# Two-layer hybrid block: windowed attention, convolution, state-space scan, gated merge, feed-forward

A Trainium2 kernel in Tile, and a series of changes to it. Each change is traced through the code, then its result is given.

Each of the two layers multiplies its input, scaled by the norm's weights, by streamed weight chunks on PE, with every operand split into a high and a low `float32r` part and three matmuls per product. The main line runs the input products, the convolution, the gated branches and the feed-forward network, with results in the four `mm` banks of PSUM, except the key and value products `pkv`, which go to `aux`. Two generators, `attention_layer` and `ssm_layer`, are advanced by one step after each main unit through `aside()`, and `ATT_AT`, `ATT_LAG` and `SSM_AT` say which block or octet moves at which step; they work in the four `aux` banks. Most SBUF tiles share the tag `u2` with 60 slots. Tile derives all semaphores from the order in which the code reads and writes tiles, so that order decides which data a reader sees.

## The inputs

The reference program's inputs, by name, type and shape:

~~~text
x: float32 [1, 512, 1024]
norm_mix: float32 [2, 1024]
w_in: float32 [2, 1024, 5888]
b_gate: float32 [2, 3072]
attn_sinks: float32 [2, 8]
w_attn_o: float32 [2, 512, 1024]
conv_w: float32 [2, 3, 512]
w_conv_o: float32 [2, 512, 1024]
ssm_a_re: float32 [2, 32, 64]
ssm_a_im: float32 [2, 32, 64]
ssm_b_re: float32 [2, 32, 64, 16]
ssm_b_im: float32 [2, 32, 64, 16]
ssm_c_re: float32 [2, 32, 16, 64]
ssm_c_im: float32 [2, 32, 16, 64]
ssm_d: float32 [2, 512]
ssm_log_dt: float32 [2, 32]
w_ssm_glu: float32 [2, 512, 512]
w_ssm_o: float32 [2, 512, 1024]
w_mix_o: float32 [2, 1024, 1024]
norm_ffn: float32 [2, 1024]
w_ffn_in: float32 [2, 1024, 5632]
w_ffn_out: float32 [2, 2816, 1024]
norm_final: float32 [1024]
~~~

## The kernel

This version passes the check below.

~~~python
from contextlib import ExitStack
import numpy as np
import concourse.bass as bass
import concourse.tile as tile
from concourse import mybir
from concourse._compat import with_exitstack
F32 = mybir.dt.float32
F32R = mybir.dt.float32r
I32 = mybir.dt.int32
AF = mybir.ActivationFunctionType
ALU = mybir.AluOpType
PSUM = bass.MemoryType.PSUM
P = 128
D = 1024
S = 512
DEPTH = 2
KT = D // P
NH = 8
NKV = 2
HD = 64
NB = S // P
ROT = 16
HALF = ROT // 2
THETA = 500000.0
CW = 512
GRP = 16
NSTATE = 64
TJ = 8
NCK = S // TJ
FFN = 2816
NFT = FFN // P
EPS = 1e-6
SSM_AT = [(0, 1, 13, 15, 17, 18, 21, 29), (14, 15, 17, 19, 21, 22, 25, 30), (18, 19, 21, 23, 25, 26, 29, 31), (22, 23, 25, 27, 29, 30, 33, 34)]
ATT_AT, ATT_LAG = (0, 1, 3, 5, 7), 4
FGROUPS = [(0, 8), (8, 16), (16, 22)]
OFF_K, OFF_V, OFF_CB, OFF_CC, OFF_CX, OFF_U, OFF_G = 512, 640, 768, 1280, 1792, 2304, 2816
V_NM, V_NF, V_BG, V_CW, V_SD, V_SK, V_LEN = 0, 8, 16, 40, 52, 56, 64
V_FIN = DEPTH * V_LEN
V_ALL = V_FIN + 8
@with_exitstack
def hybrid_kernel(ctx, tc, xin, wst, vec, ssp, ssb, cst, out):
    nc = tc.nc
    V, A, T = nc.vector, nc.scalar, nc.tensor
    cp = ctx.enter_context(tc.tile_pool(name="cp", bufs=1))
    wp = ctx.enter_context(tc.tile_pool(name="wp", bufs=3))
    up = ctx.enter_context(tc.tile_pool(name="up", bufs=1))
    ap = ctx.enter_context(tc.tile_pool(name="ap", bufs=1))
    sp = ctx.enter_context(tc.tile_pool(name="sp", bufs=2))
    ps = ctx.enter_context(tc.tile_pool(name="ps", bufs=1, space=PSUM))
    NU2 = 60
    NWP, NRAW, AHEAD = 3, 2, 2
    def u2(shape, dt=F32, name="u2"):
        return up.tile(shape, dt, tag="u2", bufs=NU2, name=name)
    def mmps(shape, name):
        return ps.tile(shape, F32, tag="mm", bufs=4, name=name)
    def auxps(shape, name):
        return ps.tile(shape, F32, tag="aux", bufs=4, name=name)
    def small(shape, name, dt=F32, bufs=2):
        return sp.tile(shape, dt, tag=name, bufs=bufs, name=name)
    vecs = cp.tile([P, V_ALL], F32, name="vecs")
    nc.scalar.dma_start(vecs, vec)
    csts = cp.tile([P, 4 * P + NB * ROT + GRP], F32, name="csts")
    mask = csts[:, 0 : 3 * P]
    ident = csts[:, 3 * P : 4 * P]
    rope = csts[:, 4 * P : 4 * P + NB * ROT].rearrange("p (n two e) -> p n two e", n=NB, two=2)
    same_h = csts[:, 4 * P + NB * ROT :]
    ones = cp.tile([P, P], F32, name="ones")
    nc.gpsimd.memset(ones, 1.0)
    sizes = []
    for l in range(DEPTH):
        sizes += [1024] * 22
        for b in range(3):
            sizes += [1024] * KT + [S] * 12 if b == 2 else [1024] * 2 + [S, 1024] * 6 + [S] * 2
        sizes += [1024] * KT
        for f0, f1 in FGROUPS:
            sizes += [1024] * (2 * (f1 - f0)) + [(f1 - f0) * P] * KT
    ready = []
    loaded = [0]
    def load_chunk(queue=nc.sync):
        i = loaded[0]
        if i == len(sizes):
            return
        loaded[0] += 1
        n = sizes[i]
        raw = wp.tile([P, 1024], F32, tag="raw", bufs=NRAW, name="raw")
        queue.dma_start(raw[:, :n], wst[i, :, :n])
        hi = wp.tile([P, 1024], F32R, tag="whi", bufs=NWP, name="whi")
        lo = wp.tile([P, 1024], F32R, tag="wlo", bufs=NWP, name="wlo")
        A.copy(hi[:, :n], raw[:, :n])
        V.tensor_tensor(out=lo[:, :n], in0=raw[:, :n], in1=hi[:, :n].bitcast(F32), op=ALU.subtract)
        ready.append((hi, lo))
    def chunk():
        while len(ready) <= AHEAD and loaded[0] < len(sizes):
            load_chunk()
        return ready.pop(0)
    between = []
    def flush():
        while between:
            between.pop(0)()
    def mm3(o, w, x, start, stop, mixed=False):
        (wh, wl), (xh, xl) = w, x
        for i, (a, b) in enumerate(((wh, xh), (wh, xl), (wl, xh))):
            T.matmul(o, a, b, start=start and i == 0, stop=stop and i == 2)
            if mixed and between:
                between.pop(0)()
    def gemm(o, w, kcols, xs):
        n = len(xs)
        for k in range(n):
            c = kcols(k)
            mm3(o, (w[0][:, c], w[1][:, c]), xs[k], k == 0, k == n - 1, mixed=True)
    def split(src, scale, shape=(P, S), hi=None, lo=None):
        if hi is None:
            hi, lo = u2(list(shape), F32R, "hi"), u2(list(shape), F32R, "lo")
        if scale is None:
            A.copy(hi, src)
            V.tensor_tensor(out=lo, in0=src, in1=hi.bitcast(F32), op=ALU.subtract)
        else:
            A.activation(hi, src, AF.Copy, scale=scale)
            V.scalar_tensor_tensor(
                out=lo, in0=src, scalar=scale, in1=hi.bitcast(F32), op0=ALU.mult, op1=ALU.subtract
            )
        return hi, lo
    def norm_accumulate(x, k, ssum):
        sq = u2([P, S], F32, "sq")
        A.activation(sq, x, AF.Square)
        if k == 0:
            return sq
        V.tensor_tensor(out=ssum, in0=ssum, in1=sq, op=ALU.add)
        return ssum
    def norm_steps(ssum, want_r2, got):
        pm = auxps([P, NB], "pm")
        for i in range(NB):
            T.matmul(pm[:, i : i + 1], ssum[:, i * P : (i + 1) * P], ones[:, 0:1], start=True, stop=True)
        ms = small([P, NB], "n_ms")
        V.tensor_scalar(out=ms, in0=pm, scalar1=1.0 / D, scalar2=EPS, op0=ALU.mult, op1=ALU.add)
        hs = small([P, NB], "n_hs")
        V.tensor_scalar(out=hs, in0=ms, scalar1=-0.5, scalar2=None, op0=ALU.mult)
        half = small([P, NB], "n_half", I32)
        V.tensor_scalar(out=half, in0=ms.bitcast(I32), scalar1=1, scalar2=None, op0=ALU.logical_shift_right)
        y0 = small([P, NB], "n_y0", I32)
        V.tensor_scalar(out=y0, in0=half, scalar1=-1.0, scalar2=float(0x5F3759DF), op0=ALU.mult, op1=ALU.add)
        y = y0.bitcast(F32)
        for it in range(3):
            t = small([P, NB], f"n_t{it}")
            V.tensor_tensor(out=t, in0=y, in1=y, op=ALU.mult)
            V.tensor_tensor(out=t, in0=t, in1=hs, op=ALU.mult)
            yn = small([P, NB], f"n_y{it + 1}")
            V.scalar_tensor_tensor(out=yn, in0=t, scalar=1.5, in1=y, op0=ALU.add, op1=ALU.mult)
            y = yn
        dg = u2([P, NB, P], F32, "dg")
        for i in range(NB):
            V.tensor_scalar(out=dg[:, i], in0=ident, scalar1=y[:, i : i + 1], scalar2=None, op0=ALU.mult)
        yield
        pr = auxps([P, S], "pr")
        T.matmul(pr, ones, dg.rearrange("p n q -> p (n q)"), start=True, stop=True)
        rb = ap.tile([P, S], F32, tag="rb", bufs=2, name="rb")
        A.copy(rb, pr)
        r2 = None
        if want_r2:
            r2 = ap.tile([P, S], F32, tag="r2", bufs=1, name="r2")
            V.tensor_tensor(out=r2, in0=rb, in1=rb, op=ALU.mult)
        got += [y, rb, r2]
        yield
    def vcol(l, base, i):
        return vecs[:, l * V_LEN + base + i : l * V_LEN + base + i + 1]
    def ts(out, in0, s1, s2, o0, o1=None):
        if s2 is None:
            V.tensor_scalar(out=out, in0=in0, scalar1=s1, scalar2=None, op0=o0)
        else:
            V.tensor_scalar(out=out, in0=in0, scalar1=s1, scalar2=s2, op0=o0, op1=o1)
        return out
    def tt(out, a, b, op):
        V.tensor_tensor(out=out, in0=a, in1=b, op=op)
        return out
    def stt(out, a, s, b, o0, o1):
        V.scalar_tensor_tensor(out=out, in0=a, scalar=s, in1=b, op0=o0, op1=o1)
        return out
    KC = lambda k: slice(k * P, (k + 1) * P)
    load_chunk(nc.scalar)
    xt = [u2([P, S], F32, "x") for _ in range(KT)]
    for k in range(KT):
        nc.sync.dma_start(xt[k], xin[:, k])
    xg = [split(xt[k], vcol(0, V_NM, k)) for k in range(KT)]
    nc.sync.dma_start(csts, cst)
    def u_products(ssum):
        pus, got = [], []
        norm = norm_steps(ssum, True, got)
        for o in range(4):
            w = chunk()
            pu = mmps([P, S], "pu")
            gemm(pu, w, KC, xg)
            pus.append(pu)
            if 1 <= o <= 2:
                next(norm)
        return pus, got
    ssum = None
    for k in range(KT):
        ssum = norm_accumulate(xt[k], k, ssum)
    pus, rs_ = u_products(ssum)
    NQ = 16
    LQ = DEPTH * NQ
    sspt = cp.tile([P, 3, LQ], F32, name="sspt")
    nc.scalar.dma_start(sspt, ssp)
    hb = cp.tile([P, DEPTH, 24], F32, name="hb")
    sink8 = cp.tile([P, DEPTH, NH], F32, name="sink8")
    for l in range(DEPTH):
        ts(sink8[:, l], vecs[:, l * V_LEN + V_SK : l * V_LEN + V_SK + NH], 8.0, None, ALU.mult)
        ts(hb[:, l], vecs[:, l * V_LEN + V_BG : l * V_LEN + V_BG + 24], 0.5, None, ALU.mult)
    _n = [0]
    def tiny(dt=F32, shape=(P, LQ)):
        _n[0] += 1
        return cp.tile(list(shape), dt, name=f"ssm_c{_n[0]}")
    def tmp(dt=F32, shape=(P, LQ)):
        return sp.tile(list(shape), dt, tag="ssm_tmp", bufs=8, name="ssm_tmp")
    MAGIC = 12582912.0
    def round_of(x, factor):
        k = tmp()
        ts(k, x, factor, MAGIC, ALU.mult, ALU.add)
        k2 = tmp()
        ts(k2, k, MAGIC, None, ALU.subtract)
        return k2
    def exp_of(x0):
        x = ts(tmp(), x0, -87.0, 88.0, ALU.max, ALU.min)
        k = round_of(x, 1.4426950408889634)
        f = stt(tmp(), k, -0.693359375, x, ALU.mult, ALU.add)
        f = stt(tmp(), k, 2.12194440e-4, f, ALU.mult, ALU.add)
        p = ts(tmp(), f, 1.0 / 5040, None, ALU.mult)
        q = tmp()
        for c in (1.0 / 720, 1.0 / 120, 1.0 / 24, 1.0 / 6, 0.5, 1.0):
            stt(q, p, c, f, ALU.add, ALU.mult)
            p, q = q, p
        e = ts(q, k, 127.0, 8388608.0, ALU.add, ALU.mult)
        ei = sp.tile([P, LQ], I32, tag="ssm_ei", bufs=1, name="ssm_ei")
        V.tensor_copy(ei, e)
        o = tiny()
        stt(o, p, 1.0, ei.bitcast(F32), ALU.add, ALU.mult)
        return o
    def sincos_of(y):
        k = round_of(y, 1.0 / (2 * np.pi))
        c1 = 6.28125
        c2 = 0.0019350051879882812
        c3 = 2 * np.pi - c1 - c2
        r = stt(tmp(), k, -c1, y, ALU.mult, ALU.add)
        r = stt(tmp(), k, -c2, r, ALU.mult, ALU.add)
        r = stt(tmp(), k, -c3, r, ALU.mult, ALU.add)
        h = ts(tmp(), r, 0.5, None, ALU.mult)
        h2 = tt(tmp(), h, h, ALU.mult)
        fact = [1.0]
        for i in range(1, 15):
            fact.append(fact[-1] * i)
        def poly(n0):
            cs = [(-1) ** i / fact[2 * i + n0] for i in range(7)]
            p = ts(tmp(), h2, cs[6], None, ALU.mult)
            for i in range(5, 0, -1):
                p = stt(tmp(), p, cs[i], h2, ALU.add, ALU.mult)
            return p, cs[0]
        p, c0 = poly(1)
        s = stt(tiny(), p, c0, h, ALU.add, ALU.mult)
        p, c0 = poly(0)
        c = ts(tiny(), p, c0, None, ALU.add)
        return double_angle(c, s)
    def double_angle(c, s):
        s2 = stt(tiny(), s, 2.0, c, ALU.mult, ALU.mult)
        t = tt(tmp(), s, s, ALU.mult)
        c2 = ts(tiny(), t, -2.0, 1.0, ALU.mult, ALU.add)
        return c2, s2
    a_re, a_im, logdt = sspt[:, 0], sspt[:, 1], sspt[:, 2]
    dt = exp_of(logdt)
    er = exp_of(tt(tiny(), a_re, dt, ALU.mult))
    c1_, s1_ = sincos_of(tt(tiny(), a_im, dt, ALU.mult))
    pw = cp.tile([P, 2, 9, LQ], F32, name="pw")
    V.memset(pw[:, 0, 0], 1.0)
    V.memset(pw[:, 1, 0], 0.0)
    tt(pw[:, 0, 1], er, c1_, ALU.mult)
    tt(pw[:, 1, 1], er, s1_, ALU.mult)
    for lo_, hi_, by in ((2, 3, 1), (3, 5, 2), (5, 9, 4)):
        n = hi_ - lo_
        dst = [pw[:, i, lo_:hi_] for i in range(2)]
        src = [pw[:, i, lo_ - by : hi_ - by] for i in range(2)]
        m = [pw[:, i, by : by + 1].to_broadcast([P, n, LQ]) for i in range(2)]
        t1 = sp.tile([P, 4, LQ], F32, tag="pw_t1", bufs=1, name="pw_t1")
        t2 = sp.tile([P, 4, LQ], F32, tag="pw_t2", bufs=1, name="pw_t2")
        tt(t1[:, :n], src[0], m[0], ALU.mult)
        tt(t2[:, :n], src[1], m[1], ALU.mult)
        tt(dst[0], t1[:, :n], t2[:, :n], ALU.subtract)
        tt(t1[:, :n], src[0], m[1], ALU.mult)
        tt(t2[:, :n], src[1], m[0], ALU.mult)
        tt(dst[1], t1[:, :n], t2[:, :n], ALU.add)
    den = tt(tmp(), a_re, a_re, ALU.mult)
    d2 = tt(tmp(), a_im, a_im, ALU.mult)
    den = tt(tmp(), den, d2, ALU.add)
    rden = tiny()
    V.reciprocal(rden, den)
    nre = ts(tiny(), pw[:, 0, 1], -1.0, None, ALU.add)
    nim = pw[:, 1, 1]
    f_re, f_im = tiny(), tiny()
    t = tt(tmp(), nre, a_re, ALU.mult)
    t2 = tt(tmp(), nim, a_im, ALU.mult)
    t = tt(tmp(), t, t2, ALU.add)
    tt(f_re, t, rden, ALU.mult)
    t = tt(tmp(), nim, a_re, ALU.mult)
    t2 = tt(tmp(), nre, a_im, ALU.mult)
    t = tt(tmp(), t, t2, ALU.subtract)
    tt(f_im, t, rden, ALU.mult)
    cph, sph = c1_, s1_
    r8 = er
    for _ in range(3):
        cph, sph = double_angle(cph, sph)
        r8 = tt(tiny(), r8, r8, ALU.mult)
    bd = [cp.tile([P, 4 * 130], F32, name=f"bd{i}") for i in range(2)]
    for b_ in bd:
        nc.gpsimd.memset(b_, 0.0)
    kpad = cp.tile([P, 15 * GRP], F32, name="kpad")
    nc.gpsimd.memset(kpad[:, 0 : 7 * GRP], 0.0)
    vhl = [cp.tile([P, 2, NKV, 3 * HD], F32R, name=f"v{i}") for i in range(2)]
    for v in vhl:
        nc.gpsimd.memset(v.bitcast(F32), 0.0)
    def cplx(o_re, o_im, a, b, t1, t2, neg_im=False):
        tt(t1, a[0], b[0], ALU.mult)
        tt(t2, a[1], b[1], ALU.mult)
        tt(o_re, t1, t2, ALU.subtract)
        tt(t1, a[0], b[1], ALU.mult)
        tt(t2, a[1], b[0], ALU.mult)
        if neg_im:
            stt(o_im, t1, -1.0, t2, ALU.mult, ALU.subtract)
        else:
            tt(o_im, t1, t2, ALU.add)
    def pair(name, n=2):
        t = u2([P, n, 4, NCK], F32, name)
        return [t[:, i] for i in range(n)]
    def ssm_tables(l, store):
        qs = slice(l * NQ, (l + 1) * NQ)
        b_c = cp.tile([P, 4, NQ, GRP], F32, tag="b_c", name="b_c")
        nc.gpsimd.dma_start(b_c, ssb[:, l])
        bb = cp.tile([P, 2, NQ, GRP], F32, tag="bb", name="bb")
        fb = [f[:, qs].unsqueeze(2).to_broadcast([P, NQ, GRP]) for f in (f_re, f_im)]
        t1, t2 = [u2([P, NQ, GRP], F32, "bt") for _ in range(2)]
        cplx(bb[:, 0], bb[:, 1], [b_c[:, 0], b_c[:, 1]], fb, t1, t2)
        tab = cp.tile([P, 2, NQ, NCK], F32, tag="tab", name="tab")
        store += [b_c, bb, tab]
        yield
        tc_, tn_ = tab[:, 0], tab[:, 1]
        V.memset(tc_[:, :, 0:1], 1.0)
        V.memset(tn_[:, :, 0:1], 0.0)
        c, s = cph[:, qs], sph[:, qs]
        n = 1
        while n < NCK:
            t1 = u2([P, NQ, 32], F32, "tabt")[:, :, :n]
            t2 = u2([P, NQ, 32], F32, "tabt")[:, :, :n]
            ang = [v.unsqueeze(2).to_broadcast([P, NQ, n]) for v in (c, s)]
            cplx(tc_[:, :, n : 2 * n], tn_[:, :, n : 2 * n], [tc_[:, :, :n], tn_[:, :, :n]], ang, t1, t2)
            n *= 2
            if n < NCK:
                s2, c2, t = small([P, NQ], "ph_s"), small([P, NQ], "ph_c"), small([P, NQ], "ph_t")
                stt(s2, s, 2.0, c, ALU.mult, ALU.mult)
                tt(t, s, s, ALU.mult)
                ts(c2, t, -2.0, 1.0, ALU.mult, ALU.add)
                c, s = c2, s2
            if n in (16, 32):
                yield
        yield
    def ssm_octet(l, o, ut, store, yso):
        b_c, bb, tab = store
        qs = slice(4 * o, 4 * o + 4)
        q0 = l * NQ + 4 * o
        shape = [P, 4, TJ, GRP]
        cl = [u2(shape, F32, "cl") for _ in range(2)]
        t1, t2 = u2(shape, F32, "clt"), u2(shape, F32, "clt")
        def powers(j0):
            return [
                pw[:, i, j0 : j0 + TJ, q0 : q0 + 4].rearrange("p j q -> p q j").unsqueeze(3).to_broadcast(shape)
                for i in range(2)
            ]
        cplx(
            cl[0], cl[1], [b_c[:, 2 + i, qs].unsqueeze(2).to_broadcast(shape) for i in range(2)], powers(0),
            t1, t2, neg_im=True,
        )
        yield
        xb = [u2(shape, F32, "xb") for _ in range(2)]
        cplx(xb[0], xb[1], [bb[:, i, qs].unsqueeze(2).to_broadcast(shape) for i in range(2)], powers(1), t1, t2)
        for i in range(2):
            for g2 in range(2):
                rows = slice(g2 * 64, g2 * 64 + 64)
                dst = bd[i][rows].rearrange("p (q w) -> p q w", w=130)[:, :, 0:P]
                A.copy(dst.rearrange("p q (h g) -> p q h g", g=8)[:, :, :, g2], bb[rows, i, qs])
        yield
        pk = auxps([P, P], "pk")
        for q in range(4):
            for i in range(2):
                T.matmul(
                    pk, bd[i][:, q * P : (q + 1) * P], cl[i][:, q].rearrange("p j h -> p (j h)"),
                    start=(q == 0 and i == 0), stop=(q == 3 and i == 1),
                )
        stt(kpad[:, 7 * GRP : 8 * GRP], same_h, vcol(l, V_SD, o), pk[:, 0:GRP], ALU.mult, ALU.add)
        A.copy(kpad[:, 8 * GRP :], pk[:, GRP:])
        mt = sp.tile([P, 8, P], F32, tag="mt", bufs=1, name="mt")
        for jr in range(TJ):
            nc.gpsimd.dma_start(mt[jr * GRP : (jr + 1) * GRP], kpad[:, jr * GRP : jr * GRP + P])
        vt = []
        for i in range(2):
            pv = auxps([P, 4, P], "pv")
            for q in range(4):
                T.transpose(pv[:, q], xb[i][:, q].rearrange("p j h -> p (j h)"), ident)
            v = u2([P, 4, P], F32, "vt")
            A.copy(v, pv)
            vt.append(v)
        yield
        pv = auxps([P, 2, 4, NCK], "pvv")
        for i in range(2):
            for g in range(8):
                q, g2 = g // 2, g % 2
                T.matmul(
                    pv[g2 * 64 : g2 * 64 + 64, i, q], vt[i][:, q, g2 * 64 : g2 * 64 + 64], ut[:, g],
                    start=True, stop=True,
                )
        tcs = [tab[:, i, qs] for i in range(2)]
        rt, w = pair("s_rw")
        A.copy(rt, r8[:, q0 : q0 + 4].unsqueeze(2).to_broadcast([P, 4, NCK]))
        V.memset(rt[:, :, 0:1], 0.0)
        t1, t2 = pair("s_t")
        z = pair("s_z")
        f2 = lambda x: x.rearrange("p q c -> p (q c)")
        for i in range(2):
            tt(t1, pv[:, i], tcs[0], ALU.mult)
            tt(t2, pv[:, 1 - i], tcs[1], ALU.mult)
            tt(w, t1, t2, ALU.subtract if i else ALU.add)
            V.tensor_tensor_scan(
                out=f2(z[i]), data0=f2(rt), data1=f2(w), initial=0.0, op0=ALU.mult, op1=ALU.add
            )
        xs = pair("s_x")
        cplx(xs[0], xs[1], z, tcs, t1, t2)
        yield
        py = [auxps([P, 4, NCK], "py") for _ in range(2)]
        yj = u2([P, 8, NCK], F32, "yj")
        def inside(q, g2):
            T.matmul(py[g2][:, q], mt[:, 2 * q + g2], ut[:, 2 * q + g2], start=True, stop=False)
        def across(q, g2, i):
            rows = slice(g2 * 64, g2 * 64 + 64)
            T.matmul(
                py[g2][:, q, 1:NCK], cl[i][rows, q].rearrange("p j h -> p (j h)"),
                xs[i][rows, q, 0 : NCK - 1], start=False, stop=(i == 1),
            )
        for q in range(4):
            for g2 in range(2):
                between.append(lambda q=q, g2=g2: inside(q, g2))
            for i in range(2):
                for g2 in range(2):
                    between.append(lambda q=q, g2=g2, i=i: across(q, g2, i))
        yield
        flush()
        for g2 in range(2):
            A.copy(yj.rearrange("p (q g2) c -> p q g2 c", g2=2)[:, :, g2], py[g2])
        yd = u2([P, S], F32, "yd")
        for j in range(TJ):
            nc.gpsimd.dma_start(yd[:, j * NCK : (j + 1) * NCK], yj[j * GRP : (j + 1) * GRP])
        yield
        y2 = u2([P, S], F32, "y2")
        A.activation(y2, yd, AF.Square)
        ts(y2, y2, 0.044715, 1.0, ALU.mult, ALU.add)
        tt(y2, y2, yd, ALU.mult)
        A.activation(y2, y2, AF.Tanh, scale=float(np.sqrt(2.0 / np.pi)))
        stt(yd, y2, 1.0, yd, ALU.add, ALU.mult)
        yield
        yso[o] = (yd, split(yd, 0.5))
        yield
    def ssm_layer(l, uts, yso):
        store = []
        yield from ssm_tables(l, store)
        octets = [ssm_octet(l, o, uts[o], store, yso) for o in range(4)]
        for t in range(max(SSM_AT[3]) + 1):
            for o in range(4):
                if t in SSM_AT[o]:
                    next(octets[o])
            yield
    def rows_of(n, pq, pkv, vs):
        qk = [u2([P, 8, HD], F32, "qr"), u2([P, 4, HD], F32, "kr")]
        r = rcol[:, n : n + 1]
        A.activation(qk[0], pq.rearrange("p (h d) -> p h d", d=HD), AF.Copy, scale=r)
        kin = pkv[:, 0:P].rearrange("p (h d) -> p h d", d=HD)
        for dup in range(2):
            A.activation(
                qk[1].rearrange("p (h two) d -> p h two d", two=2)[:, :, dup], kin, AF.Copy, scale=r
            )
        A.activation(vs[:, n], pkv[:, P : 2 * P], AF.Copy, scale=r)
        for t_, nh in zip(qk, (8, 4)):
            cs = rope[:, n, 0].unsqueeze(1).to_broadcast([P, nh, HALF])
            sn = rope[:, n, 1].unsqueeze(1).to_broadcast([P, nh, HALF])
            ta, tb = small([P, nh, HALF], f"ro_a{nh}"), small([P, nh, HALF], f"ro_b{nh}")
            td, te = small([P, nh, HALF], f"ro_c{nh}"), small([P, nh, HALF], f"ro_d{nh}")
            h1, h2 = t_[:, :, 0:HALF], t_[:, :, HALF:ROT]
            tt(ta, h1, cs, ALU.mult)
            tt(tb, h2, sn, ALU.mult)
            tt(td, h2, cs, ALU.mult)
            tt(te, h1, sn, ALU.mult)
            tt(h1, ta, tb, ALU.subtract)
            tt(h2, td, te, ALU.add)
        return [t_.rearrange("p h d -> p (h d)") for t_ in qk]
    def attention(l, n, qkf, vs, kt, ot):
        pq = auxps([P, 4, P], "pq")
        for j in range(4):
            T.transpose(pq[:, j], qkf[0][:, j * P : (j + 1) * P], ident)
        qt = split(pq, None, shape=(P, 4, P))
        pk = auxps([P, NKV, P], "pkt")
        for j in range(NKV):
            T.transpose(pk[:, j], qkf[1][:, j * P : (j + 1) * P], ident)
        toks = slice(n * P, (n + 1) * P)
        ko = slice((n % 2) * P, (n % 2) * P + P)
        split(pk, None, hi=kt[0][:, :, ko], lo=kt[1][:, :, ko])
        keys = slice(0, P) if n == 0 else slice(0, 2 * P)
        msk = mask[:, (n % 2) * P : (n % 2) * P + 256]
        yield
        def scores(k):
            st = [u2([P, 2, 256], F32, "st") for _ in range(2)]
            m8 = small([P, 4], "at_m")
            pS = [auxps([P, 2, 256], "pS") for _ in range(2)]
            for hp in range(2):
                for par in range(2):
                    rows = slice(64 * par, 64 * par + 64)
                    w = [qt[i][rows, 2 * k + hp] for i in range(2)]
                    x = [kt[i][rows, k, keys] for i in range(2)]
                    mm3(pS[par][:, hp, keys], w, x, True, True)
            c = l * V_LEN + V_SK + 4 * k
            for h in range(4):
                V.tensor_tensor_reduce(
                    out=st[h // 2][:, h % 2, keys], in0=pS[h // 2][:, h % 2, keys], in1=msk[:, keys], scale=1.0,
                    scalar=sink8[:, l, 4 * k + h : 4 * k + h + 1], op0=ALU.add, op1=ALU.max,
                    accum_out=m8[:, h : h + 1],
                )
            sink = vecs[:, c : c + 4]
            nm = small([P, 4], "at_nm")
            ts(nm, m8, -0.125, None, ALU.mult)
            es = small([P, 4], "at_es")
            tt(es, sink, nm, ALU.add)
            A.activation(es, es, AF.Exp)
            rs = small([P, 4], "at_rs")
            for h in range(4):
                s_ = st[h // 2][:, h % 2, keys]
                A.activation(s_, s_, AF.Exp, scale=0.125, bias=nm[:, h : h + 1], accum_out=rs[:, h : h + 1])
            tt(rs, rs, es, ALU.add)
            V.reciprocal(rs, rs)
            for h in range(4):
                s_ = st[h // 2][:, h % 2, keys]
                A.activation(s_, s_, AF.Copy, scale=rs[:, h : h + 1])
            return st
        def turned(st):
            pts = []
            for kb in range(1 if n == 0 else 2):
                pT = auxps([P, 4, P], "pT")
                for h in range(4):
                    T.transpose(pT[:, h], st[h // 2][:, h % 2, kb * P : (kb + 1) * P], ident)
                pts.append(split(pT, None, shape=(P, 4, P)))
            return pts
        def values(k, pts):
            po = auxps([P, 2, P], "po")
            for kb, pt in enumerate(pts):
                for par in range(2):
                    c = slice(HD, 3 * HD) if par == 0 else slice(0, 2 * HD)
                    w = [vhl[i][:, kb, k, c] for i in range(2)]
                    x = [pt[i][:, 2 * par : 2 * par + 2] for i in range(2)]
                    mm3(po, w, x, kb == 0 and par == 0, kb == len(pts) - 1 and par == 1)
            for j in range(2):
                split(po[:, j], None, hi=ot[2 * k + j][0][:, toks], lo=ot[2 * k + j][1][:, toks])
        st0 = scores(0)
        yield
        st1 = scores(1)
        pt0 = turned(st0)
        c = slice(HD, 2 * HD)
        split(
            vs[:, n].rearrange("p (k d) -> p k d", d=HD), None,
            hi=vhl[0][:, n % 2, :, c], lo=vhl[1][:, n % 2, :, c],
        )
        yield
        values(0, pt0)
        pt1 = turned(st1)
        yield
        values(1, pt1)
        yield
    for l in range(DEPTH):
        if l > 0:
            pus, rs_ = u_products(ssum)
        rcol, rb, r2 = rs_
        uts = []
        for o in range(4):
            u = u2([P, TJ, NCK], F32, "uperm")
            tt(
                u.rearrange("p j c -> p c j"), pus[o].rearrange("p (c j) -> p c j", j=TJ),
                rb.rearrange("p (c j) -> p c j", j=TJ), ALU.mult,
            )
            ut = u2([P, 8, NCK], F32, "ut")
            for jr in range(TJ):
                nc.gpsimd.dma_start(ut[jr * GRP : (jr + 1) * GRP], u[:, TJ - 1 - jr])
            uts.append(ut)
        yso = [None] * 4
        side = [ssm_layer(l, uts, yso)]
        def aside():
            for g in list(side):
                if next(g, "end") == "end":
                    side.remove(g)
        def run(units):
            for _ in units:
                aside()
        pq = [mmps([P, S], "pqb") for _ in range(NB)]
        for kk in range(4):
            w = chunk()
            for n in range(NB):
                for k2 in range(2):
                    k = 2 * kk + k2
                    mm3(
                        pq[n], [xg[k][i][:, n * P : (n + 1) * P] for i in range(2)],
                        [w[i][:, k2 * S : (k2 + 1) * S] for i in range(2)], k == 0, k == KT - 1,
                    )
            aside()
        wkv = [chunk(), chunk()]
        vs = u2([P, NB, P], F32, "vs")
        kt = [ap.tile([P, NKV, 2 * P], F32R, tag=f"kt{i}", bufs=1, name=f"kt{i}") for i in range(2)]
        ot = [(u2([P, S], F32R, "oth"), u2([P, S], F32R, "otl")) for _ in range(4)]
        blocks = []
        for n in range(NB):
            pkv = auxps([P, 256], "pkv")
            for k in range(KT):
                c = slice((k % 4) * 256, (k % 4) * 256 + 256)
                mm3(
                    pkv, [xg[k][i][:, n * P : (n + 1) * P] for i in range(2)],
                    [wkv[k // 4][i][:, c] for i in range(2)], k == 0, k == KT - 1,
                )
            blocks.append(attention(l, n, rows_of(n, pq[n], pkv, vs), vs, kt, ot))
        def attention_layer():
            for t in range(3 * ATT_LAG + ATT_AT[-1] + 1):
                for n in range(NB):
                    if t - ATT_LAG * n in ATT_AT:
                        next(blocks[n])
                yield
        cv = []
        def conv_units():
            for m in range(4):
                pc = []
                for i in range(3):
                    w = chunk()
                    p_ = mmps([P, S], "pc")
                    gemm(p_, w, KC, xg)
                    pc.append(p_)
                    if i < 2:
                        yield
                z = u2([P, S], F32, "cz")
                tt(z, pc[0], r2, ALU.mult)
                tt(z, pc[1], z, ALU.mult)
                y = u2([P, S], F32, "cy")
                A.activation(y, z, AF.Copy, scale=vcol(l, V_CW, 2 * 4 + m))
                stt(y[:, 1:], z[:, : S - 1], vcol(l, V_CW, 4 + m), y[:, 1:], ALU.mult, ALU.add)
                stt(y[:, 2:], z[:, : S - 2], vcol(l, V_CW, m), y[:, 2:], ALU.mult, ALU.add)
                tt(y, pc[2], y, ALU.mult)
                tt(y, y, rb, ALU.mult)
                cv.append(split(y, None))
                yield
        merged = [None] * KT
        mg = [None] * KT
        def gate(b, m):
            pg = mmps([P, S], "pg")
            gemm(pg, chunk(), KC, xg)
            g = u2([P, S], F32, "g")
            tt(g, pg, rb, ALU.mult)
            A.activation(g, g, AF.Tanh, scale=0.5, bias=hb[:, l, b * 8 + m : b * 8 + m + 1])
            return g
        def project(b, m, op, g):
            py = mmps([P, S], "py")
            gemm(py, chunk(), KC, op)
            if merged[m] is None:
                merged[m] = u2([P, S], F32, "merged")
                stt(merged[m], g, 1.0, py, ALU.add, ALU.mult)
                return
            gv, pv = g, py
            if b == 2:
                gv = g.rearrange("p (c j) -> p c j", j=TJ)
                pv = py.rearrange("p (j c) -> p c j", j=TJ)
            stt(gv, gv, 1.0, pv, ALU.add, ALU.mult)
            tt(merged[m], merged[m], g, ALU.add)
            if b == 2:
                mg[m] = split(merged[m], 0.5)
        def branch_units(b, op):
            before = None
            for m in range(KT + 1):
                g = gate(b, m) if m < KT else None
                if before is not None:
                    project(b, m - 1, op, before)
                    yield
                before = g
        g2 = []
        def gate_units():
            for m in range(KT):
                g2.append(gate(2, m))
                yield
        side.insert(0, attention_layer())
        run(conv_units())
        run(branch_units(1, cv))
        run(branch_units(0, ot))
        run(gate_units())
        while side:
            aside()
        gl = []
        for m in range(4):
            pz = mmps([P, S], "pz")
            gemm(pz, chunk(), KC, [y[1] for y in yso])
            sg = u2([P, S], F32, "sg")
            A.activation(sg, pz, AF.Tanh, scale=0.5)
            stt(sg, sg, 1.0, yso[m][0], ALU.add, ALU.mult)
            gl.append(split(sg, 0.25))
        for m in range(KT):
            project(2, m, gl, g2[m])
        xres, xg2, ssum = [], [], None
        for m in range(KT):
            w = chunk()
            px = mmps([P, S], "px")
            gemm(px, w, lambda k: slice(k * P, (k + 1) * P), mg)
            xo = u2([P, S], F32, "xres")
            nc.sync.dma_start(xo, (xin if l == 0 else xspill)[:, m])
            tt(xo, xo, px, ALU.add)
            xres.append(xo)
            xg2.append(split(xo, vcol(l, V_NF, m)))
            ssum = norm_accumulate(xo, m, ssum)
        rs_ = []
        norm2 = norm_steps(ssum, False, rs_)
        last_layer = l == DEPTH - 1
        if not last_layer:
            xspill = ctx.enter_context(tc.tile_pool(name="dr", bufs=1, space=bass.MemoryType.DRAM)).tile(
                [P, KT, S], F32, name="xspill"
            )
        xg, ssum = [], None
        for gi, (f0, f1) in enumerate(FGROUPS):
            hid = []
            for f in range(f0, f1):
                pg, pu = mmps([P, S], "pfg"), mmps([P, S], "pfu")
                for p_ in (pg, pu):
                    w = chunk()
                    gemm(p_, w, KC, xg2)
                    if f == 0:
                        next(norm2)
                rb2 = rs_[1]
                ga, ub, th = u2([P, S], F32, "ga"), u2([P, S], F32, "ub"), u2([P, S], F32, "th")
                tt(ga, pg, rb2, ALU.mult)
                A.activation(th, ga, AF.Tanh, scale=0.5)
                tt(ub, pu, rb2, ALU.mult)
                stt(ga, th, 1.0, ga, ALU.add, ALU.mult)
                tt(ga, ga, ub, ALU.mult)
                hid.append(split(ga, 0.5))
            nk = f1 - f0
            for m in range(KT):
                w = chunk()
                px = mmps([P, S], "pfo")
                gemm(px, w, lambda k: slice(k * P, (k + 1) * P), hid)
                tt(xres[m], xres[m], px, ALU.add)
                if gi == len(FGROUPS) - 1:
                    if last_layer:
                        ssum = norm_accumulate(xres[m], m, ssum)
                    else:
                        nc.sync.dma_start(xspill[:, m], xres[m])
                        xg.append(split(xres[m], vcol(l + 1, V_NM, m)))
                        ssum = norm_accumulate(xres[m], m, ssum)
    rs_ = []
    for _ in norm_steps(ssum, False, rs_):
        pass
    rb = rs_[1]
    for m in range(KT):
        y = u2([P, S], F32, "yout")
        stt(y, xres[m], vecs[:, V_FIN + m : V_FIN + m + 1], rb, ALU.mult, ALU.mult)
        nc.sync.dma_start(out[:, m], y)
def _perm():
    o = np.arange(4)[:, None, None]
    h = np.arange(GRP)[None, :, None]
    g = np.arange(8)[None, None, :]
    return ((8 * o + g) * GRP + h).reshape(-1)
def _pkc(w, c0, c1):
    k = w.shape[0] // P
    return w[:, c0:c1].reshape(k, P, c1 - c0).transpose(1, 0, 2).reshape(P, -1)
def _weights(i):
    pm = _perm()
    chunks = []
    for l in range(DEPTH):
        w = i["w_in"][l]
        wu = w[:, OFF_U : OFF_U + CW][:, pm]
        for o in range(4):
            chunks.append(_pkc(wu, o * P, (o + 1) * P))
        for kk in range(4):
            chunks.append(_pkc(w[kk * 256 : (kk + 1) * 256], 0, 512))
        for kk in range(2):
            chunks.append(_pkc(w[kk * 512 : (kk + 1) * 512], OFF_K, OFF_K + 256))
        for m in range(4):
            for off in (OFF_CC, OFF_CX, OFF_CB):
                chunks.append(_pkc(w, off + m * P, off + (m + 1) * P))
        wg = i["w_ssm_glu"][l][pm][:, pm]
        outs = {0: i["w_attn_o"][l], 1: i["w_conv_o"][l], 2: i["w_ssm_o"][l][pm]}
        for b in (1, 0, 2):
            gates = [_pkc(w, OFF_G + b * D + m * P, OFF_G + b * D + (m + 1) * P) for m in range(KT)]
            outp = [_pkc(outs[b], m * P, (m + 1) * P) for m in range(KT)]
            if b == 2:
                chunks += gates + [_pkc(wg, m * P, (m + 1) * P) for m in range(4)] + outp
            else:
                chunks.append(gates[0])
                for m in range(KT - 1):
                    chunks += [gates[m + 1], outp[m]]
                chunks.append(outp[KT - 1])
        for m in range(KT):
            chunks.append(_pkc(i["w_mix_o"][l], m * P, (m + 1) * P))
        fi, fo = i["w_ffn_in"][l], i["w_ffn_out"][l]
        for f0, f1 in FGROUPS:
            for f in range(f0, f1):
                chunks.append(_pkc(fi, f * P, (f + 1) * P))
                chunks.append(_pkc(fi, FFN + f * P, FFN + (f + 1) * P))
            for m in range(KT):
                chunks.append(_pkc(fo[f0 * P : f1 * P], m * P, (m + 1) * P))
    st = np.zeros((len(chunks), P, 1024), np.float32)
    for n, c in enumerate(chunks):
        st[n, :, : c.shape[1]] = c
    return st
def _layout(i):
    a = {}
    a["xin"] = np.ascontiguousarray(i["x"][0].T.reshape(KT, P, S).transpose(1, 0, 2))
    a["wst"] = _weights(i)
    pm = _perm()
    vec = np.zeros((P, V_ALL), np.float32)
    for l in range(DEPTH):
        b = l * V_LEN
        vec[:, b + V_NM : b + V_NM + 8] = i["norm_mix"][l].reshape(KT, P).T
        vec[:, b + V_NF : b + V_NF + 8] = i["norm_ffn"][l].reshape(KT, P).T
        vec[:, b + V_BG : b + V_BG + 24] = i["b_gate"][l].reshape(24, P).T
        vec[:, b + V_CW : b + V_CW + 12] = i["conv_w"][l].reshape(12, P).T
        vec[:, b + V_SD : b + V_SD + 4] = i["ssm_d"][l][pm].reshape(4, P).T
        vec[:, b + V_SK : b + V_SK + 8] = i["attn_sinks"][l].reshape(NKV, 2, 2).transpose(0, 2, 1).reshape(1, NH)
    vec[:, V_FIN:] = i["norm_final"].reshape(KT, P).T
    a["vec"] = vec
    ssp = np.zeros((P, 3, DEPTH * 16), np.float32)
    for n, name in enumerate(("ssm_a_re", "ssm_a_im")):
        ssp[:, n] = i[name].reshape(DEPTH, 16, 2, NSTATE).transpose(2, 3, 0, 1).reshape(P, -1)
    ld = np.repeat(i["ssm_log_dt"].reshape(DEPTH, 16, 2, 1), NSTATE, axis=3)
    ssp[:, 2] = ld.transpose(2, 3, 0, 1).reshape(P, -1)
    a["ssp"] = ssp
    ssb = np.zeros((P, DEPTH, 4, 16, GRP), np.float32)
    for n, name in enumerate(("ssm_b_re", "ssm_b_im")):
        ssb[:, :, n] = i[name].reshape(DEPTH, 16, 2, NSTATE, GRP).transpose(2, 3, 0, 1, 4).reshape(P, DEPTH, 16, GRP)
    for n, name in enumerate(("ssm_c_re", "ssm_c_im")):
        ssb[:, :, 2 + n] = i[name].reshape(DEPTH, 16, 2, GRP, NSTATE).transpose(2, 4, 0, 1, 3).reshape(P, DEPTH, 16, GRP)
    a["ssb"] = ssb
    q = np.arange(P)[:, None]
    kj = np.arange(P)[None, :]
    own, before = (np.where(ok, 0.0, -8e30).astype(np.float32) for ok in (kj <= q, kj > q))
    mask = np.concatenate([own, before, own], 1)
    inv = (np.float32(THETA) ** (-np.arange(0, ROT, 2, dtype=np.float32) / np.float32(ROT))).astype(np.float32)
    ang = (np.arange(S, dtype=np.float32)[:, None] * inv[None, :]).astype(np.float64)
    rope = np.stack([np.cos(ang), np.sin(ang)], 1).astype(np.float32)
    rope = rope.reshape(NB, P, 2, HALF).transpose(1, 0, 2, 3).reshape(P, -1)
    a["cst"] = np.concatenate([mask, np.eye(P, dtype=np.float32), rope, np.repeat(np.eye(GRP, dtype=np.float32), 8, 0)], 1)
    return a
def kernel(**inputs):
    import concourse.bacc as bacc
    from concourse.bass_utils import run_bass_kernel_spmd
    arrays = _layout({k: np.asarray(v) for k, v in inputs.items()})
    nc = bacc.Bacc("TRN2", target_bir_lowering=False, num_devices=1)
    args = [
        nc.dram_tensor(n, arrays[n].shape, F32, kind="ExternalInput").ap()
        for n in ("xin", "wst", "vec", "ssp", "ssb", "cst")
    ]
    args.append(nc.dram_tensor("out", (P, KT, S), F32, kind="ExternalOutput").ap())
    with tile.TileContext(nc) as tc:
        hybrid_kernel(tc, *args)
    r = run_bass_kernel_spmd(nc, [arrays], core_ids=[0])
    o = r.results[0]["out"]
    return np.ascontiguousarray(o.transpose(1, 0, 2).reshape(D, S).T)[None]
~~~

## The check

Each version is built for the chip and then run in the instruction-level simulator with its race detector on. The run must end, and the outputs must be finite and agree with the reference within bounds. A version can fail by a data race (a PSUM bank conflict among them), a semaphore race, a deadlock, NaN or inf, wrong values, a read of memory that it has not written, or a refusal by the build. The simulator fills memory that was never written with NaN and refuses most reads of bytes that still belong to an earlier tile. Tile gives a tile its slot at its first write; tiles of one tag take their slots in the order in which the code first writes them, while other ready work may be reordered; a deadlock over slots is found when the kernel is built.

## Change 1, to the kernel above

~~~diff
--- before.py
+++ after.py
@@ -30,7 +30,7 @@
 FFN = 2816
 NFT = FFN // P
 EPS = 1e-6
-SSM_AT = [(0, 1, 13, 15, 17, 18, 21, 29), (14, 15, 17, 19, 21, 22, 25, 30), (18, 19, 21, 23, 25, 26, 29, 31), (22, 23, 25, 27, 29, 30, 33, 34)]
+SSM_AT = [(0, 1, 13, 15, 17, 20, 29), (14, 15, 17, 19, 21, 24, 30), (18, 19, 21, 23, 25, 28, 31), (22, 23, 25, 27, 29, 32, 33)]
 ATT_AT, ATT_LAG = (0, 1, 3, 5, 7), 4
 FGROUPS = [(0, 8), (8, 16), (16, 22)]
 OFF_K, OFF_V, OFF_CB, OFF_CC, OFF_CX, OFF_U, OFF_G = 512, 640, 768, 1280, 1792, 2304, 2816
@@ -93,21 +93,16 @@
         while len(ready) <= AHEAD and loaded[0] < len(sizes):
             load_chunk()
         return ready.pop(0)
-    between = []
-    def flush():
-        while between:
-            between.pop(0)()
-    def mm3(o, w, x, start, stop, mixed=False):
+    def mm3(o, w, x, start, stop):
         (wh, wl), (xh, xl) = w, x
-        for i, (a, b) in enumerate(((wh, xh), (wh, xl), (wl, xh))):
-            T.matmul(o, a, b, start=start and i == 0, stop=stop and i == 2)
-            if mixed and between:
-                between.pop(0)()
+        T.matmul(o, wh, xh, start=start, stop=False)
+        T.matmul(o, wh, xl, start=False, stop=False)
+        T.matmul(o, wl, xh, start=False, stop=stop)
     def gemm(o, w, kcols, xs):
         n = len(xs)
         for k in range(n):
             c = kcols(k)
-            mm3(o, (w[0][:, c], w[1][:, c]), xs[k], k == 0, k == n - 1, mixed=True)
+            mm3(o, (w[0][:, c], w[1][:, c]), xs[k], k == 0, k == n - 1)
     def split(src, scale, shape=(P, S), hi=None, lo=None):
         if hi is None:
             hi, lo = u2(list(shape), F32R, "hi"), u2(list(shape), F32R, "lo")
@@ -140,7 +135,7 @@
         y0 = small([P, NB], "n_y0", I32)
         V.tensor_scalar(out=y0, in0=half, scalar1=-1.0, scalar2=float(0x5F3759DF), op0=ALU.mult, op1=ALU.add)
         y = y0.bitcast(F32)
-        for it in range(3):
+        for it in range(4):
             t = small([P, NB], f"n_t{it}")
             V.tensor_tensor(out=t, in0=y, in1=y, op=ALU.mult)
             V.tensor_tensor(out=t, in0=t, in1=hs, op=ALU.mult)
@@ -432,22 +427,16 @@
         yield
         py = [auxps([P, 4, NCK], "py") for _ in range(2)]
         yj = u2([P, 8, NCK], F32, "yj")
-        def inside(q, g2):
-            T.matmul(py[g2][:, q], mt[:, 2 * q + g2], ut[:, 2 * q + g2], start=True, stop=False)
-        def across(q, g2, i):
-            rows = slice(g2 * 64, g2 * 64 + 64)
-            T.matmul(
-                py[g2][:, q, 1:NCK], cl[i][rows, q].rearrange("p j h -> p (j h)"),
-                xs[i][rows, q, 0 : NCK - 1], start=False, stop=(i == 1),
-            )
         for q in range(4):
             for g2 in range(2):
-                between.append(lambda q=q, g2=g2: inside(q, g2))
+                T.matmul(py[g2][:, q], mt[:, 2 * q + g2], ut[:, 2 * q + g2], start=True, stop=False)
             for i in range(2):
                 for g2 in range(2):
-                    between.append(lambda q=q, g2=g2, i=i: across(q, g2, i))
-        yield
-        flush()
+                    rows = slice(g2 * 64, g2 * 64 + 64)
+                    T.matmul(
+                        py[g2][:, q, 1:NCK], cl[i][rows, q].rearrange("p j h -> p (j h)"),
+                        xs[i][rows, q, 0 : NCK - 1], start=False, stop=(i == 1),
+                    )
         for g2 in range(2):
             A.copy(yj.rearrange("p (q g2) c -> p q g2 c", g2=2)[:, :, g2], py[g2])
         yd = u2([P, S], F32, "yd")
@@ -860,7 +849,8 @@
     ]
     args.append(nc.dram_tensor("out", (P, KT, S), F32, kind="ExternalOutput").ap())
     with tile.TileContext(nc) as tc:
-        hybrid_kernel(tc, *args)
+        with tc.manual_schedule(engines={mybir.EngineType.PE}):
+            hybrid_kernel(tc, *args)
     r = run_bass_kernel_spmd(nc, [arrays], core_ids=[0])
     o = r.results[0]["out"]
     return np.ascontiguousarray(o.transpose(1, 0, 2).reshape(D, S).T)[None]
~~~

The change issues the `py` matmuls directly instead of through `between`, drops one `ssm_octet` yield, retimes `SSM_AT`, adds a fourth Newton step in `norm_steps`, and puts PE under `manual_schedule`. Two things are to be checked: whether PE's fixed code order can always obtain its `aux`, `mm` and `u2` slots, and whether each `SSM_AT` row matches the yields of `ssm_octet` so `yso` is filled.

`attention`, `ssm_octet` and `norm_steps` read every `aux` tile before their next `yield`. The largest set alive in code order is two, the `pS` pair or the `py` pair, against 4 slots. `mm` reaches exactly 4 with `pus` and with `pqb`, `conv_units` holds 3, and no side step takes an `mm` tile. `u2` is fullest in the unit that follows t = 14: `xg` 16, `ut` 4, `vs` 1, `ot` 8, block 2's `pt1` 4, block 3's `qt` and `st` 4, octet tiles 8, `cv` 8, `g` 2 and `merged` 4 make 59 of 60. A first write on these tags waits only for accesses that stand before it, and so does one on the single-slot `mt`, which octets 0 to 2 read at t = 17, 21 and 25 just before the next octet writes it. The weight load inside the second `chunk()` of `wkv` waits for the `pkv` matmuls coded after it, but PE needs that chunk only after them, so the pinned order closes no circle.

`ssm_octet` now has seven yields, and each `SSM_AT` row has seven ascending entries. `range(max(SSM_AT[3]) + 1)` covers t = 0 to 33, so the seventh `next`, at 29, 30, 31 and 33, runs `yso[o] = (yd, split(yd, 0.5))`. `while side:` drains the generators before the GLU reads `yso`.

Verdict: it passes the check.

Result: the version passed the check.

## Change 2, on top of change 1

~~~diff
--- before.py
+++ after.py
@@ -31,7 +31,7 @@
 NFT = FFN // P
 EPS = 1e-6
 SSM_AT = [(0, 1, 13, 15, 17, 20, 29), (14, 15, 17, 19, 21, 24, 30), (18, 19, 21, 23, 25, 28, 31), (22, 23, 25, 27, 29, 32, 33)]
-ATT_AT, ATT_LAG = (0, 1, 3, 5, 7), 4
+ATT_AT, ATT_LAG = (0, 2, 4, 6, 8), 2
 FGROUPS = [(0, 8), (8, 16), (16, 22)]
 OFF_K, OFF_V, OFF_CB, OFF_CC, OFF_CX, OFF_U, OFF_G = 512, 640, 768, 1280, 1792, 2304, 2816
 V_NM, V_NF, V_BG, V_CW, V_SD, V_SK, V_LEN = 0, 8, 16, 40, 52, 56, 64
@@ -185,7 +185,7 @@
             pu = mmps([P, S], "pu")
             gemm(pu, w, KC, xg)
             pus.append(pu)
-            if 1 <= o <= 2:
+            if o >= 2:
                 next(norm)
         return pus, got
     ssum = None
@@ -849,7 +849,7 @@
     ]
     args.append(nc.dram_tensor("out", (P, KT, S), F32, kind="ExternalOutput").ap())
     with tile.TileContext(nc) as tc:
-        with tc.manual_schedule(engines={mybir.EngineType.PE}):
+        if True:
             hybrid_kernel(tc, *args)
     r = run_bass_kernel_spmd(nc, [arrays], core_ids=[0])
     o = r.results[0]["out"]
~~~

The change retimes attention to steps (0, 2, 4, 6, 8) with a lag of 2, moves the `norm_steps` calls to the last two products, and removes `manual_schedule`. Two things are to be checked: whether each half of `kt` and `vhl` survives until the next block's last `scores` and `values` read it, and whether the `py` accumulation keeps its order without a pinned PE.

Block n now steps at t = 2n, 2n+2, 2n+4, 2n+6 and 2n+8. Its first step writes half n % 2 of `kt` at `ko`, and its third writes that half of `vhl`. Block 1 runs `scores(0)` at t = 4 and `scores(1)` at t = 6, both with `keys` equal to `slice(0, 2 * P)`, where half 0 should hold block 0. Block 2's first step is also at t = 4, after block 1's in the loop over `n`, and fills half 0 with its own keys.

So `scores(0)` is right, while `scores(1)` scores tokens 256 to 383 under the mask meant for tokens 0 to 127. `vhl` goes the same way: block 2 writes half 0 at t = 8, and block 1 runs `values(1)` at t = 10. Block 3 does this to block 2. Every access is ordered as coded and every byte was written, so no race appears, only wrong attention results for tokens 128 to 383, which the next layer spreads to later tokens.

In `py[g2]`, each `q` has one `start=True` matmul and two that add. Accesses to one bank of a tile stay in code order, so that place holds.

Verdict: it gives wrong values.

Result: the version gave wrong values.

~~~text
output 0 (1, 512, 1024): relative error 5.255e-02 (under 2e-2 is asked for); farthest at (0, 156, 970): -13.09073257446289 for -16.98334503173828
~~~

## Change 3, on top of change 1

~~~diff
--- before.py
+++ after.py
@@ -185,7 +185,7 @@
             pu = mmps([P, S], "pu")
             gemm(pu, w, KC, xg)
             pus.append(pu)
-            if 1 <= o <= 2:
+            if o >= 2:
                 next(norm)
         return pus, got
     ssum = None
@@ -508,18 +508,21 @@
                     w = [qt[i][rows, 2 * k + hp] for i in range(2)]
                     x = [kt[i][rows, k, keys] for i in range(2)]
                     mm3(pS[par][:, hp, keys], w, x, True, True)
-            c = l * V_LEN + V_SK + 4 * k
-            for h in range(4):
-                V.tensor_tensor_reduce(
-                    out=st[h // 2][:, h % 2, keys], in0=pS[h // 2][:, h % 2, keys], in1=msk[:, keys], scale=1.0,
-                    scalar=sink8[:, l, 4 * k + h : 4 * k + h + 1], op0=ALU.add, op1=ALU.max,
-                    accum_out=m8[:, h : h + 1],
+            for par in range(2):
+                tt(
+                    st[par][:, :, keys], pS[par][:, :, keys],
+                    msk[:, keys].unsqueeze(1).to_broadcast([P, 2, keys.stop]), ALU.add,
                 )
-            sink = vecs[:, c : c + 4]
+                V.tensor_reduce(
+                    out=m8[:, 2 * par : 2 * par + 2], in_=st[par][:, :, keys],
+                    op=ALU.max, axis=mybir.AxisListType.X,
+                )
+            sink = vecs[:, l * V_LEN + V_SK + 4 * k : l * V_LEN + V_SK + 4 * k + 4]
             nm = small([P, 4], "at_nm")
-            ts(nm, m8, -0.125, None, ALU.mult)
+            stt(nm, m8, 0.125, sink, ALU.mult, ALU.max)
             es = small([P, 4], "at_es")
-            tt(es, sink, nm, ALU.add)
+            tt(es, sink, nm, ALU.subtract)
+            ts(nm, nm, -1.0, None, ALU.mult)
             A.activation(es, es, AF.Exp)
             rs = small([P, 4], "at_rs")
             for h in range(4):
~~~

The change replaces the fused `tensor_tensor_reduce` in `scores` with a masked add and a `tensor_reduce`, folds the sink in afterwards, and moves the `norm_steps` calls to the last two products. Two things are to be checked: whether `es` and the `bias` of the later Exp use the same shift with the right sign, and whether each `m8` column holds its own head's maximum over `keys` alone.

`stt(nm, m8, 0.125, sink, ALU.mult, ALU.max)` makes `nm` the larger of the scaled row maximum and the sink. `tt(es, sink, nm, ALU.subtract)` then gives sink minus that shift, and only afterwards does `ts(nm, nm, -1.0, None, ALU.mult)` turn the sign. The later Exp uses `scale=0.125, bias=nm[:, h : h + 1]`, so the scores are lowered by the same shift. Numerator and denominator agree, and no exponent is above zero beyond rounding. The in-place negation follows the read for `es` and precedes the reads as `bias`, and Tile keeps both orders.

`mm3` writes `pS[par][:, hp, keys]`, and the new add reads `pS[par][:, :, keys]` with a mask of `keys.stop` columns, 128 for block 0 and 256 otherwise. `keys` starts at 0, so the shapes agree and no unwritten column is read. The reduction along X turns `[P, 2, keys.stop]` into columns `2 * par` and `2 * par + 1`. Column h thus belongs to `st[h // 2][:, h % 2]`, the indexing that the following Exp loop and the stored sinks use.

Verdict: it passes the check.

Result: the version passed the check.

## Change 4, on top of change 1

~~~diff
--- before.py
+++ after.py
@@ -185,7 +185,7 @@
             pu = mmps([P, S], "pu")
             gemm(pu, w, KC, xg)
             pus.append(pu)
-            if 1 <= o <= 2:
+            if o >= 2:
                 next(norm)
         return pus, got
     ssum = None
@@ -849,7 +849,7 @@
     ]
     args.append(nc.dram_tensor("out", (P, KT, S), F32, kind="ExternalOutput").ap())
     with tile.TileContext(nc) as tc:
-        with tc.manual_schedule(engines={mybir.EngineType.PE}):
+        if True:
             hybrid_kernel(tc, *args)
     r = run_bass_kernel_spmd(nc, [arrays], core_ids=[0])
     o = r.results[0]["out"]
~~~

The change moves the two `norm_steps` calls in `u_products` to the third and fourth products and removes `manual_schedule`, leaving PE order to the scheduler. Two things are to be checked: whether the build finds slots for all `aux`, `mm` and `u2` tiles under the new order, and whether each `py` group's `start=True` matmul stays clear of another group still accumulating in its bank.

`norm_steps` yields twice, after `dg` and after `got += [y, rb, r2]`, and `o >= 2` calls it at `o` 2 and 3, so `got` is full when `u_products` returns. Its `pm` and `pr` are each read before the next yield. In code order `aux` holds at most two live tiles of 4, `mm` at most 4 of 4, and `u2` at most 59 of 60, in the unit after t = 14. The tiles of each of these tags are first written in code order, so a first write on them waits only for earlier accesses, and a free PE order cannot hand a slot to a later tile ahead of it. The build finds a schedule.

`py[0]` and `py[1]` are separate `aux` tiles, each in its own bank. Within one, `q` runs one `start=True` matmul, then the two that add, before `q + 1` starts. The Trainium skill's page "PSUM — Partial Sum Buffer" states that the start clears the bank's written bits but not its data. Accesses to one bank of a tile are kept in code order, so every earlier group is complete when its bits are cleared.

Verdict: it passes the check.

Result: the version passed the check.

## Change 5, on top of change 4

~~~diff
--- before.py
+++ after.py
@@ -31,7 +31,7 @@
 NFT = FFN // P
 EPS = 1e-6
 SSM_AT = [(0, 1, 13, 15, 17, 20, 29), (14, 15, 17, 19, 21, 24, 30), (18, 19, 21, 23, 25, 28, 31), (22, 23, 25, 27, 29, 32, 33)]
-ATT_AT, ATT_LAG = (0, 1, 3, 5, 7), 4
+ATT_AT, ATT_LAG = (0, 2, 4, 6, 8), 4
 FGROUPS = [(0, 8), (8, 16), (16, 22)]
 OFF_K, OFF_V, OFF_CB, OFF_CC, OFF_CX, OFF_U, OFF_G = 512, 640, 768, 1280, 1792, 2304, 2816
 V_NM, V_NF, V_BG, V_CW, V_SD, V_SK, V_LEN = 0, 8, 16, 40, 52, 56, 64
~~~

The change spaces the five steps of each attention block two units apart, with `ATT_AT` at (0, 2, 4, 6, 8) and `ATT_LAG` still 4. Two things are to be checked: whether every block's `values` has written `ot` before `branch_units(0, ot)` first reads it, and whether each half of `kt` and `vhl` is read for the last time before block n+2 overwrites it.

`run` executes a unit's body and then calls `aside()`. `conv_units` yields 12 times and `branch_units(1, cv)` 8 times, so attention steps t = 0 to 19 run before the first body of `branch_units(0, ot)`. Block 3 now steps at t = 12, 14, 16, 18 and 20, and its `values(1)` falls on t = 20. The first body of that branch makes two gates and then calls `project` for m = 0, whose `gemm` reads all 512 columns of `ot[0]` to `ot[3]`. Columns 384 to 511 of `ot[2]` and `ot[3]` have no writer yet; the `split` that fills them is coded after the read.

`ot[2]` took its `u2` slot at t = 8, from block 0's `values(1)`, when tiles such as `cy` from `conv_units` had already died. The read of its high part meets bytes that an earlier tile, such as a dead `cy`, left there.

For `kt`, block n+1 runs `scores(1)` at 4n+8 and block n+2 overwrites at 4n+8; for `vhl` both fall on 4n+12. The loop over `n` takes block n+1 first, so both halves survive.

Verdict: it reads memory that it has not written, or goes out of bounds.

Result: the version read memory that it had not written, or went out of bounds.

~~~text
RuntimeError: Attempt to read data for sbuf tensor oth_806 (id: 223) accessed memory that's potentially conflicting with
  - cy_1146 (line 53, id: 285)
~~~

## Change 6, on top of change 3

~~~diff
--- before.py
+++ after.py
@@ -30,8 +30,8 @@
 FFN = 2816
 NFT = FFN // P
 EPS = 1e-6
-SSM_AT = [(0, 1, 13, 15, 17, 20, 29), (14, 15, 17, 19, 21, 24, 30), (18, 19, 21, 23, 25, 28, 31), (22, 23, 25, 27, 29, 32, 33)]
-ATT_AT, ATT_LAG = (0, 1, 3, 5, 7), 4
+SSM_AT, SSM_LAG = (0, 1, 3, 5, 7, 10), 5
+ATT_AT, ATT_LAG = (0, 2, 4, 6, 8), 2
 FGROUPS = [(0, 8), (8, 16), (16, 22)]
 OFF_K, OFF_V, OFF_CB, OFF_CC, OFF_CX, OFF_U, OFF_G = 512, 640, 768, 1280, 1792, 2304, 2816
 V_NM, V_NF, V_BG, V_CW, V_SD, V_SK, V_LEN = 0, 8, 16, 40, 52, 56, 64
@@ -449,16 +449,15 @@
         tt(y2, y2, yd, ALU.mult)
         A.activation(y2, y2, AF.Tanh, scale=float(np.sqrt(2.0 / np.pi)))
         stt(yd, y2, 1.0, yd, ALU.add, ALU.mult)
-        yield
         yso[o] = (yd, split(yd, 0.5))
         yield
     def ssm_layer(l, uts, yso):
         store = []
         yield from ssm_tables(l, store)
         octets = [ssm_octet(l, o, uts[o], store, yso) for o in range(4)]
-        for t in range(max(SSM_AT[3]) + 1):
+        for t in range(3 * SSM_LAG + SSM_AT[-1] + 1):
             for o in range(4):
-                if t in SSM_AT[o]:
+                if t - SSM_LAG * o in SSM_AT:
                     next(octets[o])
             yield
     def rows_of(n, pq, pkv, vs):
@@ -646,46 +645,40 @@
                 yield
         merged = [None] * KT
         mg = [None] * KT
-        def gate(b, m):
-            pg = mmps([P, S], "pg")
-            gemm(pg, chunk(), KC, xg)
-            g = u2([P, S], F32, "g")
-            tt(g, pg, rb, ALU.mult)
-            A.activation(g, g, AF.Tanh, scale=0.5, bias=hb[:, l, b * 8 + m : b * 8 + m + 1])
-            return g
-        def project(b, m, op, g):
-            py = mmps([P, S], "py")
-            gemm(py, chunk(), KC, op)
-            if merged[m] is None:
-                merged[m] = u2([P, S], F32, "merged")
-                stt(merged[m], g, 1.0, py, ALU.add, ALU.mult)
-                return
-            gv, pv = g, py
-            if b == 2:
-                gv = g.rearrange("p (c j) -> p c j", j=TJ)
-                pv = py.rearrange("p (j c) -> p c j", j=TJ)
-            stt(gv, gv, 1.0, pv, ALU.add, ALU.mult)
-            tt(merged[m], merged[m], g, ALU.add)
-            if b == 2:
-                mg[m] = split(merged[m], 0.5)
         def branch_units(b, op):
+            def project(m, g):
+                py = mmps([P, S], "py")
+                gemm(py, chunk(), KC, op)
+                if merged[m] is None:
+                    merged[m] = u2([P, S], F32, "merged")
+                    stt(merged[m], g, 1.0, py, ALU.add, ALU.mult)
+                else:
+                    gv, pv = g, py
+                    if b == 2:
+                        gv = g.rearrange("p (c j) -> p c j", j=TJ)
+                        pv = py.rearrange("p (j c) -> p c j", j=TJ)
+                    stt(gv, gv, 1.0, pv, ALU.add, ALU.mult)
+                    tt(merged[m], merged[m], g, ALU.add)
+                if b == 2:
+                    mg[m] = split(merged[m], 0.5)
             before = None
-            for m in range(KT + 1):
-                g = gate(b, m) if m < KT else None
-                if before is not None:
-                    project(b, m - 1, op, before)
+            for m in range(KT):
+                wg = chunk()
+                pg = mmps([P, S], "pg")
+                gemm(pg, wg, KC, xg)
+                g = u2([P, S], F32, "g")
+                tt(g, pg, rb, ALU.mult)
+                A.activation(g, g, AF.Tanh, scale=0.5, bias=hb[:, l, b * 8 + m : b * 8 + m + 1])
+                if before:
+                    project(*before)
                     yield
-                before = g
-        g2 = []
-        def gate_units():
-            for m in range(KT):
-                g2.append(gate(2, m))
-                yield
+                before = (m, g)
+            project(*before)
+            yield
         side.insert(0, attention_layer())
         run(conv_units())
         run(branch_units(1, cv))
         run(branch_units(0, ot))
-        run(gate_units())
         while side:
             aside()
         gl = []
@@ -696,8 +689,7 @@
             A.activation(sg, pz, AF.Tanh, scale=0.5)
             stt(sg, sg, 1.0, yso[m][0], ALU.add, ALU.mult)
             gl.append(split(sg, 0.25))
-        for m in range(KT):
-            project(2, m, gl, g2[m])
+        run(branch_units(2, gl))
         xres, xg2, ssum = [], [], None
         for m in range(KT):
             w = chunk()
@@ -781,15 +773,14 @@
         wg = i["w_ssm_glu"][l][pm][:, pm]
         outs = {0: i["w_attn_o"][l], 1: i["w_conv_o"][l], 2: i["w_ssm_o"][l][pm]}
         for b in (1, 0, 2):
-            gates = [_pkc(w, OFF_G + b * D + m * P, OFF_G + b * D + (m + 1) * P) for m in range(KT)]
-            outp = [_pkc(outs[b], m * P, (m + 1) * P) for m in range(KT)]
             if b == 2:
-                chunks += gates + [_pkc(wg, m * P, (m + 1) * P) for m in range(4)] + outp
-            else:
-                chunks.append(gates[0])
-                for m in range(KT - 1):
-                    chunks += [gates[m + 1], outp[m]]
-                chunks.append(outp[KT - 1])
+                for m in range(4):
+                    chunks.append(_pkc(wg, m * P, (m + 1) * P))
+            for m in range(KT + 1):
+                if m < KT:
+                    chunks.append(_pkc(w, OFF_G + b * D + m * P, OFF_G + b * D + (m + 1) * P))
+                if m > 0:
+                    chunks.append(_pkc(outs[b], (m - 1) * P, m * P))
         for m in range(KT):
             chunks.append(_pkc(i["w_mix_o"][l], m * P, (m + 1) * P))
         fi, fo = i["w_ffn_in"][l], i["w_ffn_out"][l]
~~~

The change gives the SSM octets and attention blocks uniform lags, merges two `ssm_octet` steps, and runs the third branch's gates after the GLU through `branch_units`, reordering `_weights` accordingly. Two things are to be checked: whether each entry of `sizes` covers the columns of the chunk now at its index, and whether each half of `kt` and `vhl` outlives its last reader under `ATT_LAG` 2.

For `b == 2`, `sizes` still lists eight entries of 1024 and then twelve of `S`, which is 512. `_weights` now emits the four GLU chunks at indices 0 to 3, gate 0 at 4, gate 1 at 5, output 0 at 6, gate 2 at 7, output 1 at 8 and gate 3 at 9. A gate chunk has 1024 columns, so index 9 is the first whose entry is too short. `load_chunk` writes `hi[:, :n]` with n = 512, while `gemm(pg, wg, KC, xg)` runs k = 0 to 7.

At k = 4 the first matmul reads columns 512 to 639 of `whi`, which this tile never wrote. `whi` has 3 slots used in order, so those bytes belong to index 6, loaded with all 1024 columns. The read is refused in layer 0.

`ATT_LAG` 2 is a second fault: block 2 overwrites half 0 of `kt` at t = 4, block 1's `scores(1)` reads it at t = 6, and `vhl` is lost likewise. Those bytes are written, so it only spoils values that are compared after the run, which the read stops first.

Verdict: it reads memory that it has not written, or goes out of bounds.

Result: the version read memory that it had not written, or went out of bounds.

~~~text
RuntimeError: Attempt to read data for sbuf tensor whi_3701 (id: 633) accessed memory that's potentially conflicting with
  - whi_3608 (line 87, id: 620)
~~~
